# A change to a kernel

A Trainium2 kernel in Tile for eight cores. Each change is traced through the code before it is run; then its result is given, and at the end why.

## The inputs

From the reference program:

~~~python
D_MODEL = 1024
BATCH = 1
SEQ = 256
DEPTH = 2
N_HEADS = 16
N_KV_HEADS = 4
HEAD_DIM = D_MODEL // N_HEADS
KV_GROUP = N_HEADS // N_KV_HEADS
QKV_DIM = (N_HEADS + 2 * N_KV_HEADS) * HEAD_DIM
SCALE = HEAD_DIM ** -0.5
GRID_W = 64
ROPE_THETA = 10000.0
ROPE_AXIS_DIM = HEAD_DIM // 2
Q_BLOCK = 128
WINDOW = 128
N_MIXERS = 2
N_REL_BUCKETS = 32
REL_MAX_DIST = 128
N_GROUPS = 4
EXPERTS_PER_GROUP = 4
N_EXPERTS = N_GROUPS * EXPERTS_PER_GROUP
TOP_K_IN_GROUP = 2
D_EXPERT = D_MODEL // 2
NORM_EPS = 1e-6
NEG_INF = -1e30
kernel_name = 'hybrid_axial_window_gqa_hier_moe_encoder'
_drawn_inputs = setup_float32
def setup_float32(seed: int = 0) -> dict:
    key = jax.random.key(0)
    ks = jax.random.split(key, 16)
    f32 = jnp.float32
    nrm = lambda k, shape, scale: jax.random.normal(k, shape, f32) * scale
    return {
        'x': nrm(ks[0], (BATCH, SEQ, D_MODEL), 1.0),
        'ln_mix': 1.0 + nrm(ks[1], (DEPTH, D_MODEL), 0.02),
        'w_qkv': nrm(ks[2], (DEPTH, D_MODEL, QKV_DIM), D_MODEL ** -0.5),
        'q_norm': 1.0 + nrm(ks[3], (DEPTH, HEAD_DIM), 0.02),
        'k_norm': 1.0 + nrm(ks[4], (DEPTH, HEAD_DIM), 0.02),
        'w_o': nrm(ks[5], (DEPTH, N_HEADS * HEAD_DIM, D_MODEL), (N_HEADS * HEAD_DIM) ** -0.5),
        'rel_bias': nrm(ks[6], (N_HEADS, N_REL_BUCKETS), 0.5),
        'sinks': nrm(ks[7], (DEPTH // N_MIXERS, N_HEADS), 0.5),
        'ln_ffn': 1.0 + nrm(ks[8], (DEPTH, D_MODEL), 0.02),
        'w_group': nrm(ks[9], (DEPTH, D_MODEL, N_GROUPS), D_MODEL ** -0.5),
        'w_expert': nrm(ks[10], (DEPTH, D_MODEL, N_EXPERTS), D_MODEL ** -0.5),
        'w1': nrm(ks[11], (DEPTH, N_EXPERTS, D_MODEL, D_EXPERT), D_MODEL ** -0.5),
        'w3': nrm(ks[12], (DEPTH, N_EXPERTS, D_MODEL, D_EXPERT), D_MODEL ** -0.5),
        'w2': nrm(ks[13], (DEPTH, N_EXPERTS, D_EXPERT, D_MODEL), D_EXPERT ** -0.5),
    }
def setup_float32(seed=0):
    import zlib
    import numpy as np
    out = dict(_drawn_inputs(seed))
    spreads = {}
    factors = {'ln_mix': 8.0, 'q_norm': 3.485, 'k_norm': 8.0, 'sinks': 8.0}
    for name, (base, spread) in spreads.items():
        noise = np.random.default_rng([zlib.crc32(name.encode()), seed]).standard_normal(out[name].shape)
        drawn = base * np.exp(spread * noise) if base else spread * noise
        out[name] = __import__('jax').numpy.asarray(drawn.astype(out[name].dtype))
    for name, factor in factors.items():
        out[name] = (out[name] * factor).astype(out[name].dtype)
    return out
def setup_inputs():
    return {k: jnp.asarray(v).astype(jnp.bfloat16) for k, v in setup_float32(0).items()}
~~~

## The kernel

This version passes the check below. Parts that the changes do not touch are left out, as marked.

~~~python
import math
import numpy as np
import ml_dtypes
import concourse.bass as bass
from concourse import mybir
F32 = mybir.dt.float32
F16 = mybir.dt.float16
BF = mybir.dt.bfloat16
ACT = mybir.ActivationFunctionType
ALU = mybir.AluOpType
AX = mybir.AxisListType
GROUPS = [list(range(8))]
W_START, W_QKV, W_QKV2, W_NORM, W_NORM2, W_SOFT, W_WO, W_WO2, W_ROUTE, W_SLOT, W_SUM, W_SUM2 = 5, 1, 5, 1, 1, 6, 2, 1, 6, 3, 4, 5
DEPTH = 4
A_END, B_END = (8, 9), (13, 15)
APART = 2.0**83
C = 64
SHARD8 = ("core_a", "core_b", "hbm")
def input_shard_spec():
    return {
        "x": (None, SHARD8, None),
        "rel_bias": (SHARD8, None),
        "sinks": (None, SHARD8),
        "w1": (None, SHARD8, None, None),
        "w3": (None, SHARD8, None, None),
        "w2": (None, SHARD8, None, None),
    }
def _t5_bucket(rel):
    nb, max_exact = 16, 8
    ret = np.where(rel > 0, nb, 0)
    n = np.abs(rel)
    large = max_exact + (
        np.log(np.maximum(n, 1).astype(np.float32) / np.float32(max_exact))
        / np.float32(math.log(128 / max_exact))
        * np.float32(nb - max_exact)
    ).astype(np.int32)
    large = np.minimum(large, nb - 1)
    return ret + np.where(n < max_exact, n, large)
def _constants():
# ... lines 40 to 44 left out
    rotm[rot, p] = 1.0
    block = (p[:, None] // 64 == p[None, :] // 64).astype(np.float32)
    pos = np.arange(256)
    row, col = pos // 64, pos % 64
    fr = 10000.0 ** (-(np.arange(16, dtype=np.float32) * 2.0 / 32.0))
    ar, ac = row[:, None] * fr[None], col[:, None] * fr[None]
    cos = np.concatenate([np.cos(ar), np.cos(ar), np.cos(ac), np.cos(ac)], 1).astype(np.float32).T
    sin = np.concatenate([-np.sin(ar), np.sin(ar), -np.sin(ac), np.sin(ac)], 1).astype(np.float32).T
# ... lines 53 to 57 left out
    perm[p, 32 * jj + 16 * T + q] = 1.0
    upper = (p[:, None] <= p[None, :]).astype(np.float32)
    iota = np.tile(np.arange(1, C + 1, dtype=np.float32), (128, 1))
    rel = np.arange(512) - 255
    onehot = np.zeros((33, 512), np.float32)
    bk = _t5_bucket(rel)
    for u in range(512):
        if abs(rel[u]) <= 128:
            onehot[bk[u], u] = 1.0
        else:
            onehot[32, u] = 1.0
    bc = np.zeros((128, 128), np.float32)
    bc[0:4] = (p // 32)[None, :] == np.arange(4)[:, None]
    t32 = p % 32
    sel = (t32[:, None] == t32[None, :]).astype(np.float32) / 1024
    b16 = np.concatenate([ident, bc, rotm, block, sel, perm, upper, iota, ident[::-1], perm.T], 1).astype(ml_dtypes.bfloat16)
    return f32, onehot.astype(ml_dtypes.bfloat16), b16
def kernel(tc, ins, outs):
# ... lines 76 to 78 left out
    d_one = nc.inline_tensor(conehot, name="k_one")
    d_b16 = nc.inline_tensor(cb16, name="k_b16")
    d_tv = nc.dram_tensor("tv_scratch", [2, 512], BF)
    ET = mybir.EngineType
    with (
        tc.sbuf_pool(name="w", bufs=1) as wp,
        tc.sbuf_pool(name="k", bufs=1) as kp,
        tc.sbuf_pool(name="x", bufs=1) as xp,
        tc.sbuf_pool(name="s", bufs=1) as sp,
        tc.psum_pool(name="ps", bufs=7) as pp,
        tc.psum_pool(name="wps", bufs=1) as wps,
    ):
        def bank(dt=F32, n=512):
            return pp.tile([128, n], dt, name="bank", tag="bank")
        r_hi = xp.tile([128, 8, 256], BF, name="r_hi")
        r_lo = xp.tile([128, 8, 256], BF, name="r_lo")
        r_ss = xp.tile([1, 8, 32], F32, name="r_ss")
        r_o = xp.tile([128, 8, 32], F16, name="r_o")
        r_h = xp.tile([128, 8, 256], BF, name="r_h")
        r_m = xp.tile([128, 2, 2], F16, name="r_m")
        r_c = xp.tile([128, 2, 2], F32, name="r_c")
        r_y = xp.tile([128, 8, 256], F16, name="r_y")
        r_out = xp.tile([128, 8, 256], BF, name="r_out")
        shared = [b[:] for b in (r_hi, r_lo, r_ss, r_o, r_h, r_m, r_c, r_y, r_out)]
        warm_ps = wps.tile([128, 512], F32, name="warm_ps")
        xin = kp.tile([128, 256], BF, name="xin")
        kb = kp.tile([128, 9 * 128 + C], BF, name="kb")
        gvec = kp.tile([16, 128], BF, name="gvec")
        qvec = kp.tile([4, 128], BF, name="qvec")
        wz = kp.tile([128, 512], BF, name="wz")
        nc.vector.memset(wz[:], 1.0)
        xrow = sp.tile([32, 1024], BF, name="xrow", tag="pt")
        gvec2 = kp.tile([16, 128], BF, name="gvec2")
        pid = nc.sync.partition_id()
        kvh = pid // 2
        nc.scalar.dma_start(out=xrow[:], in_=ins["x"][0])
        nc.scalar.dma_start(out=gvec[:], in_=ins["ln_mix"][:, :].rearrange("i (k c) -> (i k) c", c=128))
        nc.scalar.dma_start(out=kb[:, 0:128], in_=d_b16[:, 0:128])
        nc.vector.memset(qvec[:], 0.0)
        for w, u, nm in ((0, 0, "q_norm"), (0, 1, "q_norm"), (1, 0, "k_norm")):
            nc.gpsimd.dma_start(out=qvec[2 * w : 2 * w + 2, 64 * u : 64 * u + 64], in_=ins[nm][:, :])
        nc.scalar.preload_act_table_set("natural_log_exp_and_others")
        idb, bcb, rotb, blockb = (kb[:, 128 * i : 128 * i + 128] for i in range(4))
        flipb = kb[:, 896 + C : 1024 + C]
        wqkv = wp.tile([128, 8, 256], BF, name="wqkv")
        wo = wp.tile([128, 8, 1024], BF, name="wo")
        w1, w3, w2 = [], [], []
        for i in range(2):
            w1.append(wp.tile([128, 2, 8, 512], BF, name=f"w1{i}"))
            w3.append(wp.tile([128, 2, 8, 512], BF, name=f"w3{i}"))
            w2.append(wp.tile([128, 2, 4, 1024], BF, name=f"w2{i}"))
        def load_qkv(i):
            src = ins["w_qkv"][i].rearrange("(k p) c -> p k c", p=128)
            return [
                (wqkv[:, :, 128:192], src[:, :, bass.ds(kvh * 64 + 1024, 64)]),
                (wqkv[:, :, 192:256], src[:, :, bass.ds(kvh * 64 + 1280, 64)]),
                (wqkv[:, 0:4, 0:128], src[:, 0:4, bass.ds(pid * 128, 128)]),
                (wqkv[:, 4:8, 0:128], src[:, 4:8, bass.ds(pid * 128, 128)]),
            ]
        def load_wo(i):
            src = ins["w_o"][i].rearrange("(k p) c -> p k c", p=128)
            return [(wo[:, k, :], src[:, k, :]) for k in range(8)]
        def load_w13(i):
            ls = []
            for e in range(2):
                for wt, nm in ((w1, "w1"), (w3, "w3")):
                    src = ins[nm][i, e].rearrange("(k p) c -> p k c", p=128)
                    ls += [(wt[i][:, e, k : k + 2, :], src[:, k : k + 2, :]) for k in range(0, 8, 2)]
            return ls
        def load_w2(i):
            ls = []
            for m in (0, 2):
                for n in range(2):
                    for e in range(2):
                        src = ins["w2"][i, e].rearrange("(k p) c -> p k c", p=128)
                        cs = slice(512 * n, 512 * n + 512)
                        ls.append((w2[i][:, e, m : m + 2, cs], src[:, m : m + 2, cs]))
            return ls
        def after(inst, dep, why):
            tc.add_manual_dep(
                inst.ins,
                dep.ins.name,
                mybir.DependencyInfo(mybir.DependencyClass.Sync, mybir.DependencyReason.DATA),
                reason=why,
            )
        in_flight = []
        def stream(pieces, dep=None):
            for out, src in pieces:
                d = nc.sync.dma_start(out=out, in_=src)
                if dep is not None:
                    after(d, dep, "weights behind the exchange")
                    dep = None
                if len(in_flight) >= DEPTH:
                    after(d, in_flight[-DEPTH], "few weight loads in flight")
                in_flight.append(d)
        kf = kp.tile([128, 512], F32, name="kf")
        km = kp.tile([128, 640], F32, name="km")
        kh = kp.tile([128, 4 * 128 + C], F16, name="kh")
        grow = kp.tile([4, 2, 256], BF, name="grow")
        sinkb = kp.tile([1, 2], BF, name="sinkb")
        wrb = kp.tile([128, 2, 8, 20], BF, name="wrb")
        rbt = kp.tile([33, 2], BF, name="rbt")
        oneh = kp.tile([33, 512], BF, name="oneh")
        rot32, block32, sel32 = km[:, 0:128], km[:, 128:256], km[:, 256:384]
        ident32, unperm32 = km[:, 384:512], km[:, 512:640]
        cosT, sinT = kf[:, 0:256], kf[:, 256:512]
        perm16, upper16 = kh[:, 0:128], kh[:, 128:256]
        iota16 = kh[:, 256 : 256 + C]
        ident16, ones16 = kh[:, 256 + C : 384 + C], kh[:, 384 + C : 512 + C]
        eps = kp.tile([128, 1], F32, name="eps")
        ones32 = kp.tile([128, 128], F32, name="ones32")
        onesb = kp.tile([1, 128], BF, name="onesb")
        gT = kp.tile([128, 36], F32, name="gT")
        gln = kp.tile([128, 2, 256], F32, name="gln")
        sink = kp.tile([128, 2], F32, name="sink")
        wr = kp.tile([128, 2, 8, 24], F32, name="wr")
        tvs = kp.tile([2, 512], BF, name="tvs")
        biasm = kp.tile([128, 2, 384], BF, name="biasm")
        nc.vector.memset(eps[:], 1e-6)
        def warm(n, cols=512):
            for _ in range(n):
                nc.tensor.matmul(warm_ps[:, 0:cols], wz[:, 0:128], wz[:, 0:cols], start=True, stop=True)
        def router_loads(i):
            nc.gpsimd.dma_start(out=wrb[:, i, :, 0:4], in_=ins["w_group"][i].rearrange("(k p) g -> p k g", p=128))
            nc.gpsimd.dma_start(out=wrb[:, i, :, 4:20], in_=ins["w_expert"][i].rearrange("(k p) g -> p k g", p=128))
        def router_constants(i):
            g = gT[:, 16 + 8 * i : 24 + 8 * i].unsqueeze(2).to_broadcast([128, 8, 20])
            nc.gpsimd.tensor_mul(wr[:, i, :, 0:20], wrb[:, i], g)
            nc.gpsimd.tensor_scalar(wr[:, i, :, 20:24], wr[:, i, :, 0:4], APART, None, op0=ALU.mult)
        def constant_loads():
            nc.gpsimd.dma_start(out=kf[0:64, :], in_=d_f32[0:64, :])
            nc.gpsimd.tensor_copy(out=km[:, 0:384], in_=kb[:, 256:640])
            for j in range(4):
                nc.gpsimd.dma_start(out=xin[32 * j : 32 * j + 32, :], in_=ins["x"][0, :, 256 * j : 256 * j + 256])
            nc.gpsimd.dma_start(out=kb[:, 640 : 896 + C], in_=d_b16[:, 640 : 896 + C])
            nc.gpsimd.tensor_copy(out=kh[:, 0 : 256 + C], in_=kb[:, 640 : 896 + C])
            nc.gpsimd.tensor_copy(out=ident16, in_=idb)
            nc.gpsimd.dma_start(out=grow[:], in_=ins["ln_ffn"][:, :].rearrange("i (j c) -> j i c", j=4))
            router_loads(0)
        def bias_loads():
            nc.gpsimd.dma_start(out=sinkb[:], in_=ins["sinks"][0:1, :])
            with nc.allow_non_contiguous_dma(reason="small"):
                nc.gpsimd.dma_start(out=rbt[0:32, :], in_=ins["rel_bias"][:, :].rearrange("h b -> b h"))
            nc.gpsimd.dma_start(out=oneh[:], in_=d_one[:, :])
        def ffn_constants():
            gp = bank()
            nc.tensor.matmul(gp[:], bcb[0:4], grow[:].rearrange("j v c -> j (v c)"), start=True, stop=True)
            nc.scalar.copy(gln[:].rearrange("p v c -> p (v c)"), gp[:])
        def bias_constants():
            tvp = bank()
            nc.tensor.matmul(tvp[0:2, :], rbt[:], oneh[:], start=True, stop=True)
            nc.scalar.copy(tvs[:], tvp[0:2, :])
            skp = bank()
            nc.tensor.matmul(skp[:, 0:2], onesb[:], sinkb[:], start=True, stop=True)
            nc.scalar.copy(sink[:], skp[:, 0:2])
            nc.gpsimd.dma_start(out=d_tv[:, :], in_=tvs[:])
        def bias_tiles():
            src = bass.AP(tensor=d_tv[:, :].tensor, offset=0, ap=[[1, 128], [512, 2], [1, 384]])
            nc.gpsimd.dma_start(out=biasm[:], in_=src)
        with (
            tc.collective(replica_groups=GROUPS, shared_outs=shared, sems=20) as cc,
            tc.manual_schedule(engines={ET.PE, ET.Activation, ET.DVE, ET.SP, ET.Pool}),
        ):
            sems = iter(cc.sems)
            def send(out_ap, in_ap, **kw):
                s = next(sems)
                inc = cc.remote_dma_broadcast_einops(out_ap, in_ap, remote_sem=s, **kw)
                cc.wait_inc(s, inc, acquire=[out_ap])
            stream(load_qkv(0)[:3])
            nc.scalar.dma_start(out=gvec2[:], in_=ins["ln_ffn"][:, :].rearrange("i (k c) -> (i k) c", c=128))
            nc.vector.memset(ones32[:], 1.0)
            nc.vector.memset(onesb[:], 1.0)
            nc.vector.memset(rbt[:], -1e30)
            nc.vector.memset(ones16, 1.0)
            xres = xin
            xT = None
            nc.gpsimd.tensor_copy(out=ident32, in_=idb)
            warm(W_START)
            xTp = bank(BF, 1024)
            for k in range(8):
                c0 = 128 * (k % 2) + 32 * (k // 2)
                nc.tensor.transpose(xTp[:, c0 : c0 + 32], xrow[:, 128 * k : 128 * k + 128], idb[0:32, 0:32])
            gTp = bank(BF, 1024)
            nc.tensor.transpose(gTp[:, 0:16], gvec[:], idb[0:16, 0:16])
            nc.scalar.copy(gT[:, 0:16], gTp[:, 0:16])
            def evacuate(n, dst, src):
                if n % 2:
                    nc.scalar.copy(dst, src)
                else:
                    nc.vector.tensor_copy(out=dst, in_=src)
            shp = lambda ap: ap.rearrange("p (b j t) -> p b j t", b=2, j=4)
            flat = lambda ap: ap.rearrange("p b j t -> p (b j t)")
            for L in range(2):
                gmix = (
                    gT[:, 8 * L : 8 * L + 8].rearrange("p (j b) -> p b j", b=2).unsqueeze(3).to_broadcast([128, 2, 4, 32])
                )
                hhi = sp.tile([128, 2, 4, 32], BF, name="hhi")
                hlo = sp.tile([128, 2, 4, 32], BF, name="hlo")
                h32 = sp.tile([128, 2, 4, 32], F32, name="h32")
                if L == 0:
                    xT = sp.tile([128, 2, 4, 32], F32, name="xT", bufs=2)
                    hhi_i = nc.vector.tensor_mul(hhi[:], shp(xTp[:, 0:256]), gmix)
                    stream(load_qkv(0)[3:], hhi_i)
                    nc.sync.dma_start(out=kb[:, 128:640], in_=d_b16[:, 128:640])
                    nc.scalar.copy(flat(xT[:]), xTp[:, 0:256])
                else:
                    x2 = sp.tile([128, 2, 4, 32], F32, name="xT", bufs=2)
                    for T in range(2):
                        ts = slice(16 * T, 16 * T + 16)
                        nc.vector.tensor_add(
                            x2[:, :, :, ts], xT[:, :, :, ts], sT[T][:, 0:128].rearrange("p (b j q) -> p b j q", b=2, j=4)
                        )
                        nc.vector.tensor_mul(hhi[:, :, :, ts], x2[:, :, :, ts], gmix[:, :, :, ts])
                    xT = x2
                send(r_hi[:], flat(hhi[:]), repeat="R p f -> S p R f")
                nc.vector.tensor_mul(h32[:], xT[:], gmix)
                nc.vector.tensor_sub(hlo[:], h32[:], hhi[:])
                send(r_lo[:], flat(hlo[:]), repeat="R p f -> S p R f")
                sqx = sp.tile([128, 8, 32], F32, name="sqx")
                nc.scalar.activation(sqx[:].rearrange("p k t -> p (k t)"), flat(xT[:]), ACT.Square)
                ssp = bank()
                for k in range(8):
                    nc.tensor.matmul(ssp[0:1, 0:32], ones32[:, 0:1], sqx[:, k, :], start=k == 0, stop=k == 7)
                ssr = sp.tile([1, 32], F32, name="ssr")
                nc.scalar.copy(ssr[:], ssp[0:1, 0:32])
                send(r_ss[:], ssr[:], repeat="R p f -> S p R f")
                if L == 0:
                    constant_loads()
                    warm(W_QKV)
                else:
                    bias_tiles()
                    nc.gpsimd.dma_start(out=kb[:, 896 + C : 1152 + C], in_=d_b16[:, 896 + C : 1152 + C])
                    router_loads(1)
                    nc.gpsimd.tensor_copy(out=unperm32, in_=kb[:, 1024 + C : 1152 + C])
                    warm(W_QKV2)
                qp, kvp = bank(), bank()
                first_hi = None
                def project(pi, out, cols, ks=range(8)):
                    part = (r_hi, r_lo)[pi]
                    hv = part[:].rearrange("p r (b j t) -> p b j r t", b=2, j=4)
                    first = None
                    for k in ks:
                        mm = nc.tensor.matmul(
                            out[:, 0:256], wqkv[:, k, cols], hv[:, k % 2, k // 2], start=pi == 0 and k == 0, stop=pi == 1 and k == 7
                        )
                        first = first or mm
                    return first
                qcols, kvcols = slice(0, 128), slice(128, 256)
                first_hi = project(0, kvp, kvcols)
                project(0, qp, qcols)
                if L == 0:
                    nc.tensor.transpose(gTp[:, 16:32], gvec2[:], idb[0:16, 0:16])
                    nc.tensor.transpose(gTp[:, 32:36], qvec[:], idb[0:4, 0:4])
                    nc.scalar.copy(gT[:, 16:36], gTp[:, 16:36])
                    nc.vector.tensor_scalar_mul(gT[:, 32:34], gT[:, 32:34], 0.125)
                if L == 0:
                    stream(load_wo(0) + load_w13(0)[: A_END[0]], first_hi)
                else:
                    stream(load_wo(1) + load_w13(1)[: A_END[1]], first_hi)
                if L == 0:
                    nc.scalar.copy(kf[64:128, :], kf[0:64, :])
                er = sp.tile([1, 256], F32, name="er")
                erh = sp.tile([1, 256], BF, name="erh")
                erl = sp.tile([1, 256], BF, name="erl")
                ssf = r_ss[:].rearrange("p r t -> p (r t)")
                nc.vector.tensor_scalar(er[:], ssf, 1e-6 / 16, 64e-12, op0=ALU.mult, op1=ALU.add)
                nc.vector.tensor_copy(out=erh[:], in_=er[:])
                nc.vector.tensor_sub(erl[:], er[:], erh[:])
                s2q, s2k, rvp = bank(), bank(), bank()
                rv = sp.tile([128, 2], F32, name="rv")
                tl = lambda nm, p: sp.tile([128, 256], F32, name=nm, bufs=2)[p, :]
                class Norm:
                    def __init__(self, b):
                        self.p = p = (slice(0, 128), slice(0, 64))[b]
                        self.raw, self.s2 = (qp, kvp)[b][p, 0:256], (s2q, s2k)[b][p, 0:256]
                        self.g = gT[p, 32 + 2 * b + L : 33 + 2 * b + L]
                    def eps(self):
                        nc.tensor.matmul(self.s2, onesb[:, self.p], erh[:], start=True, stop=False)
                        nc.tensor.matmul(self.s2, onesb[:, self.p], erl[:], start=False, stop=False)
                    def square(self):
                        p = self.p
                        self.sq = tl("sq", p)
                        nc.scalar.activation(self.sq, self.raw, ACT.Square)
                        if L == 0:
                            self.t2 = tl("t2", p)
                            nc.vector.scalar_tensor_tensor(self.t2, self.raw, self.g, sinT[p, :], op0=ALU.mult, op1=ALU.mult)
                            if p.stop == 64:
                                self.cosine()
                    def cosine(self):
                        p = self.p
                        self.t1 = tl("t1", p)
                        nc.vector.scalar_tensor_tensor(self.t1, self.raw, self.g, cosT[p, :], op0=ALU.mult, op1=ALU.mult)
                    def sums(self):
                        p = self.p
                        nc.tensor.matmul(self.s2, block32[p, p], self.sq, start=False, stop=True)
                        self.ln = tl("ln", p)
                        nc.scalar.activation(self.ln, self.s2, ACT.Ln, scale=1.0 / 64)
                    def inverse(self):
                        self.rn = tl("rn", self.p)
                        nc.scalar.activation(self.rn, self.ln, ACT.Exp, scale=-0.5)
                    def rope(self):
                        if L == 0:
                            p = self.p
                            self.ro = bank()[p, 0:256]
                            nc.tensor.matmul(self.ro, rot32[p, p], self.t2, start=True, stop=True)
                    def rotate(self):
                        self.u = tl("u", self.p)
                        nc.vector.tensor_add(self.u, self.t1, self.ro)
                    def write(self, dst):
                        if L == 0:
                            nc.vector.tensor_mul(dst, self.u, self.rn)
                        else:
                            nc.vector.scalar_tensor_tensor(dst, self.raw, self.g, self.rn, op0=ALU.mult, op1=ALU.mult)
                qn, kn = Norm(0), Norm(1)
                qt = sp.tile([128, 256], F32, name="qt")
                kt = sp.tile([128, 256], F32, name="kt")
                vs = sp.tile([128, 256], F32, name="vs")
                vt = sp.tile([128, 2, 64], F16, name="vt")
                project(1, kvp, kvcols)
                kn.square()
                nc.vector.tensor_copy(out=vs[64:128, :], in_=kvp[64:128, 0:256])
                project(1, qp, qcols, range(5))
                kn.eps()
                qn.eps()
                project(1, qp, qcols, range(5, 8))
                qn.square()
                kn.sums()
                kn.inverse()
# ... lines 407 to 414 left out
                kn.write(kt[0:64, :])
                nc.scalar.copy(kt[64:128, :], kt[0:64, :])
                if L == 0:
                    qn.rotate()
                qn.write(qt[:])
                sc = [bank() for _ in range(4)]
                if L == 1:
                    for hd in range(2):
                        for i in range(2):
                            nc.tensor.matmul(
                                sc[2 * hd + i][:, 0:256], flipb, biasm[:, hd, 128 * (1 - i) : 128 * (1 - i) + 256],
                                start=True, stop=False, skip_group_check=True,
                            )
                for i in range(2):
                    nc.tensor.matmul(
                        rvp[:, 256 + i : 257 + i], ssf[:, 128 * i : 128 * i + 128], sel32[0:1, 0:1], start=True, stop=True
                    )
                    nc.tensor.transpose(
                        rvp[:, 384 + 64 * i : 448 + 64 * i], vs[64:128, 128 * i : 128 * i + 128], ident32[64:128, 64:128]
                    )
                nc.scalar.activation(rv[:], rvp[:, 256:258], ACT.Ln, bias=eps[:])
                nc.scalar.activation(rv[:], rv[:], ACT.Exp, scale=-0.5)
                for i in range(2):
                    nc.scalar.activation(vt[:, i, :], rvp[:, 384 + 64 * i : 448 + 64 * i], ACT.Copy, scale=rv[:, i : i + 1])
                warm(W_NORM if L == 0 else W_NORM2)
                for i in range(2):
                    for hd in range(2):
                        nc.tensor.matmul(
# ... lines 443 to 445 left out
                            start=L == 0,
                            stop=True,
                            skip_group_check=L == 1,
                        )
                nm = sp.tile([128, 4], F32, name="nm")
                es = sp.tile([128, 4], F32, name="es")
                den = sp.tile([128, 4], F32, name="den")
                pe = sp.tile([128, 4, 256], F16, name="pe")
                dg = sp.tile([128, 4, 128], F16, name="dg")
                pt = sp.tile([128, 2, 2, 2, 128], F16, name="pt")
                ot = sp.tile([128, 8, 32], F16, name="ot")
                ptps = [bank(), bank()]
                op = bank()
                warm(W_SOFT)
                for n in range(4):
                    nc.vector.tensor_reduce(nm[:, n : n + 1], sc[n][:, 0:256], axis=AX.X, op=ALU.max, negate=L == 0)
                    if L == 1 and n != 2:
                        ns = slice(2 if n == 3 else n, n + 1)
                        nc.vector.tensor_scalar(
                            nm[:, ns], nm[:, ns], sink[:, n // 2 : n // 2 + 1], -1.0, op0=ALU.max, op1=ALU.mult
                        )
                if L == 1:
                    nc.vector.tensor_add(
                        es[:].rearrange("p (h i) -> p h i", h=2),
                        nm[:].rearrange("p (h i) -> p h i", h=2),
                        sink[:].unsqueeze(2).to_broadcast([128, 2, 2]),
                    )
                def exps(hd):
                    for n in (2 * hd, 2 * hd + 1):
                        nc.scalar.activation(
                            pe[:, n, :],
                            sc[n][:, 0:256],
                            ACT.Exp,
                            bias=nm[:, n : n + 1],
                            accum_out=den[:, n : n + 1],
                        )
                def transposes(ns):
                    for n in ns:
                        hd, i = n // 2, n % 2
                        nc.vector.tensor_scalar(dg[:, n, :], ident16, den[:, n : n + 1], None, op0=ALU.mult)
                        for b in range(2):
                            nc.tensor.matmul(
                                ptps[2 * hd + b][:, 128 * i : 128 * i + 128],
                                pe[:, n, 128 * b : 128 * b + 128],
                                dg[:, n, :],
                                start=True,
                                stop=True,
                            )
                def inverse(ns):
                    if L == 1:
                        nc.vector.tensor_add(den[:, ns], den[:, ns], es[:, ns])
                    nc.vector.reciprocal(den[:, ns], den[:, ns])
                def copies(hd, engines):
                    for b, copy in enumerate(engines):
                        copy(out=pt[:, b, hd].rearrange("p i q -> p (i q)"), in_=ptps[2 * hd + b][:, 0:256])
# ... lines 501 to 523 left out
                if L == 1:
# ... lines 525 to 527 left out
                    x2 = sp.tile([128, 256], F32, name="xres", bufs=2)
# ... lines 529 to 547 left out
                x2 = sp.tile([128, 256], F32, name="xres", bufs=2)
                nc.vector.tensor_add(x2[:], xres[:], wn[:, 0:256])
                xres = x2
                junk = sp.tile([128, 256], F32, name="junk", tag="sqx")
                ss = sp.tile([128, 1], F32, name="ss")
                nc.scalar.activation(junk[:], xres[:], ACT.Square, accum_out=ss[:])
                xg32 = sp.tile([128, 256], F32, name="xg32")
# ... lines 555 to 559 left out
                xT = sp.tile([128, 2, 4, 32], F32, name="xT", bufs=2)
# ... lines 561 to 563 left out
                rs = sp.tile([128, 1], F32, name="rs")
                nc.scalar.activation(rs[:], sp1[:, 0:1], ACT.Ln, bias=eps[:])
                nc.scalar.activation(rs[:], rs[:], ACT.Exp, scale=-0.5)
                hb = sp.tile([128, 256], BF, name="hb")
# ... lines 568 to 573 left out
                cw = sp.tile([32, 8, 2], F32, name="cw")
                cm = sp.tile([32, 8, 2], F16, name="cm")
                el = sp.tile([32, 16], F32, name="el")
                nc.scalar.copy(el[:], lp[0:32, 4:20])
                gm = sp.tile([32, 1], F32, name="gm")
                nc.vector.reduce_max(gm[:], lp[0:32, 20:24], axis=AX.X)
                em = sp.tile([32, 4, 4], F32, name="em")
# ... lines 581 to 589 left out
                m8 = sp.tile([32, 8], F32, name="m8")
# ... lines 591 to 593 left out
                d16 = sp.tile([32, 16], F32, name="d16")
                nc.vector.tensor_scalar(d16[:], emf, m8[:, 0:1], None, op0=ALU.subtract)
                d4 = sp.tile([32, 4], F32, name="d4")
                nc.vector.tensor_scalar(d4[:], lp[0:32, 20:24], gm[:], 1.0 / APART, op0=ALU.subtract, op1=ALU.mult)
                ex = sp.tile([32, 16], F32, name="ex")
                nc.scalar.activation(ex[:], d16[:], ACT.Exp, scale=rs[0:32])
                ge = sp.tile([32, 4], F32, name="ge")
                gs = sp.tile([32, 1], F32, name="gs")
                nc.scalar.activation(ge[:], d4[:], ACT.Exp, scale=rs[0:32], accum_out=gs[:])
                nc.scalar.preload_act_table_set("silu_and_others")
                ws = sp.tile([32, 16], F32, name="ws")
                dn = sp.tile([32, 1], F32, name="dn")
# ... lines 606 to 617 left out
                psl = sp.tile([128, 2, 2], F16, name="psl")
                nc.vector.tensor_mul(psl[:], pps[:, 0:4].rearrange("p (T e) -> p T e", T=2), r_m[:])
                count = sp.tile([128, 1], mybir.dt.int32, name="count")
                flag = sp.tile([128, 1], mybir.dt.int32, name="flag")
                def onehots():
                    pg = sp.tile([128, 2, 2, C], F16, name="pg", bufs=2)
                    pw = sp.tile([128, 2, 2, C], F16, name="pw", bufs=2)
                    te = lambda ap: ap.rearrange("p T e -> p (T e)").unsqueeze(2).to_broadcast([128, 4, C])
                    tes = lambda ap: ap.rearrange("p T e s -> p (T e) s")
                    nc.vector.tensor_tensor(
                        tes(pg[:]), iota16.unsqueeze(1).to_broadcast([128, 4, C]), te(psl[:]), op=ALU.is_equal
                    )
                    nc.gpsimd.tensor_mul(tes(pw[:]), tes(pg[:]), te(r_c[:]))
                    return pg, pw
                yall = sp.tile([128, 2, 1024], F16, name="yall")
# ... lines 633 to 635 left out
                xg = sp.tile([128, 8, 128], BF, name="xg")
# ... lines 637 to 656 left out
                if L == 1:
# ... lines 658 to 663 left out
                    xp = sp.tile([128, 384], F32, name="xp")
                    nc.vector.tensor_copy(out=xp[0:64, 0:256], in_=xpp[0:64, 0:256])
                    nc.vector.tensor_copy(out=xp[:, 256:384], in_=xpp[:, 256:384])
                pwt = sp.tile([128, 2, 128], F16, name="pwt")
                hid = sp.tile([128, 2, 4, C], BF, name="hid")
                for e, ms in ((0, range(4)), (1, range(2)), (1, range(2, 4))):
# ... lines 670 to 688 left out
                    si = sp.tile([128, 4 * C], F32, name="si", bufs=2)
# ... lines 690 to 710 left out
                with tc.If(full > C):
# ... lines 712 to 721 left out
                    with tc.For_i(1, (full + (C - 1)) // C):
# ... lines 723 to 729 left out
                        pwtr = sp.tile([128, 2, 128], F16, name="pwtr")
                        nc.vector.tensor_copy(out=pwtr[:].rearrange("p T q -> p (T q)"), in_=pwtp[:, 0:256])
                        xgr = sp.tile([128, 8, 128], BF, name="xg")
# ... lines 733 to 746 left out
                        hidr = sp.tile([128, 8, C], BF, name="hid")
                        with tc.For_i(0, 2) as e:
                            with tc.For_i(0, 4) as m:
# ... lines 750 to 759 left out
                                si = sp.tile([128, 4 * C], F32, name="si", bufs=2)
# ... lines 761 to 764 left out
                        yr = sp.tile([128, 1024], F16, name="yr", tag="pe")
# ... lines 766 to 784 left out
                for T in range(2):
                    ys = sp.tile([128, 1024], F16, name="ys", bufs=2)
# ... lines 787 to 809 left out
                else:
                    xo = sp.tile([128, 256], BF, name="xo")
# ... lines 812 to 833 left out
~~~

## The check

Each version is built for the chip and then run in the instruction-level simulator with its race detector on. The run must end, and the outputs must be finite and agree with the reference within bounds. A version can fail by a data race, a semaphore race, a deadlock, NaN or inf, wrong values, a read of memory that it has not written, or a refusal by the build. The simulator fills memory that was never written with NaN and refuses most reads of bytes that still belong to an earlier tile. Tile gives a tile its slot at its first write; tiles of one tag take their slots in the order in which the code first writes them, while other ready work may be reordered; a deadlock over slots is found when the kernel is built.

## Change 1, to the kernel above

~~~diff
--- before.py
+++ after.py
@@ -10,15 +10,15 @@
 ALU = mybir.AluOpType
 AX = mybir.AxisListType
 GROUPS = [list(range(8))]
-W_START, W_QKV, W_QKV2, W_NORM, W_NORM2, W_SOFT, W_WO, W_WO2, W_ROUTE, W_SLOT, W_SUM, W_SUM2 = 5, 1, 5, 1, 1, 6, 2, 1, 6, 3, 4, 5
+W_START, W_QKV2, W_NORM, W_NORM2, W_SOFT, W_WO, W_WO2, W_ROUTE, W_SLOT, W_SUM, W_SUM2 = 5, 5, 1, 1, 6, 2, 1, 6, 3, 4, 5
 DEPTH = 4
 A_END, B_END = (8, 9), (13, 15)
+KS = (0, 2, 4, 6, 1, 3, 5, 7)
 APART = 2.0**83
 C = 64
 SHARD8 = ("core_a", "core_b", "hbm")
 def input_shard_spec():
     return {
-        "x": (None, SHARD8, None),
         "rel_bias": (SHARD8, None),
         "sinks": (None, SHARD8),
         "w1": (None, SHARD8, None, None),
@@ -107,13 +107,14 @@
         qvec = kp.tile([4, 128], BF, name="qvec")
         wz = kp.tile([128, 512], BF, name="wz")
         nc.vector.memset(wz[:], 1.0)
-        xrow = sp.tile([32, 1024], BF, name="xrow", tag="pt")
+        xnat = sp.tile([128, 2, 1024], BF, name="xnat", tag="yall")
+        nc.sync.dma_start(out=xnat[:, 0], in_=ins["x"][0, 0:128, :])
         gvec2 = kp.tile([16, 128], BF, name="gvec2")
         pid = nc.sync.partition_id()
         kvh = pid // 2
-        nc.scalar.dma_start(out=xrow[:], in_=ins["x"][0])
+        nc.scalar.dma_start(out=kb[:, 0:128], in_=d_b16[:, 0:128])
+        nc.scalar.dma_start(out=xnat[:, 1], in_=ins["x"][0, 128:256, :])
         nc.scalar.dma_start(out=gvec[:], in_=ins["ln_mix"][:, :].rearrange("i (k c) -> (i k) c", c=128))
-        nc.scalar.dma_start(out=kb[:, 0:128], in_=d_b16[:, 0:128])
         nc.vector.memset(qvec[:], 0.0)
         for w, u, nm in ((0, 0, "q_norm"), (0, 1, "q_norm"), (1, 0, "k_norm")):
             nc.gpsimd.dma_start(out=qvec[2 * w : 2 * w + 2, 64 * u : 64 * u + 64], in_=ins[nm][:, :])
@@ -205,12 +206,11 @@
             g = gT[:, 16 + 8 * i : 24 + 8 * i].unsqueeze(2).to_broadcast([128, 8, 20])
             nc.gpsimd.tensor_mul(wr[:, i, :, 0:20], wrb[:, i], g)
             nc.gpsimd.tensor_scalar(wr[:, i, :, 20:24], wr[:, i, :, 0:4], APART, None, op0=ALU.mult)
-        def constant_loads():
+        def constant_loads(first_hi):
             nc.gpsimd.dma_start(out=kf[0:64, :], in_=d_f32[0:64, :])
             nc.gpsimd.tensor_copy(out=km[:, 0:384], in_=kb[:, 256:640])
-            for j in range(4):
-                nc.gpsimd.dma_start(out=xin[32 * j : 32 * j + 32, :], in_=ins["x"][0, :, 256 * j : 256 * j + 256])
-            nc.gpsimd.dma_start(out=kb[:, 640 : 896 + C], in_=d_b16[:, 640 : 896 + C])
+            d = nc.gpsimd.dma_start(out=kb[:, 640 : 896 + C], in_=d_b16[:, 640 : 896 + C])
+            after(d, first_hi, "constants behind the first weights")
             nc.gpsimd.tensor_copy(out=kh[:, 0 : 256 + C], in_=kb[:, 640 : 896 + C])
             nc.gpsimd.tensor_copy(out=ident16, in_=idb)
             nc.gpsimd.dma_start(out=grow[:], in_=ins["ln_ffn"][:, :].rearrange("i (j c) -> j i c", j=4))
@@ -236,7 +236,7 @@
             src = bass.AP(tensor=d_tv[:, :].tensor, offset=0, ap=[[1, 128], [512, 2], [1, 384]])
             nc.gpsimd.dma_start(out=biasm[:], in_=src)
         with (
-            tc.collective(replica_groups=GROUPS, shared_outs=shared, sems=20) as cc,
+            tc.collective(replica_groups=GROUPS, shared_outs=shared, sems=17) as cc,
             tc.manual_schedule(engines={ET.PE, ET.Activation, ET.DVE, ET.SP, ET.Pool}),
         ):
             sems = iter(cc.sems)
@@ -244,7 +244,12 @@
                 s = next(sems)
                 inc = cc.remote_dma_broadcast_einops(out_ap, in_ap, remote_sem=s, **kw)
                 cc.wait_inc(s, inc, acquire=[out_ap])
-            stream(load_qkv(0)[:3])
+            stream(load_qkv(0))
+            nc.sync.dma_start(out=kb[:, 128:640], in_=d_b16[:, 128:640])
+            for j in range(4):
+                nc.sync.dma_start(
+                    out=xin[32 * j : 32 * j + 32, :], in_=ins["x"][0, bass.ds(pid * 32, 32), 256 * j : 256 * j + 256]
+                )
             nc.scalar.dma_start(out=gvec2[:], in_=ins["ln_ffn"][:, :].rearrange("i (k c) -> (i k) c", c=128))
             nc.vector.memset(ones32[:], 1.0)
             nc.vector.memset(onesb[:], 1.0)
@@ -254,13 +259,17 @@
             xT = None
             nc.gpsimd.tensor_copy(out=ident32, in_=idb)
             warm(W_START)
-            xTp = bank(BF, 1024)
+            gTp = bank(BF, 1024)
+            xTp = [bank(BF, 1024) for _ in range(4)]
+            def transposes_x(i, k):
+                c0 = 256 * (k % 2) + 128 * i
+                nc.tensor.transpose(xTp[k // 2][:, c0 : c0 + 128], xnat[:, i, 128 * k : 128 * k + 128], idb)
             for k in range(8):
-                c0 = 128 * (k % 2) + 32 * (k // 2)
-                nc.tensor.transpose(xTp[:, c0 : c0 + 32], xrow[:, 128 * k : 128 * k + 128], idb[0:32, 0:32])
-            gTp = bank(BF, 1024)
+                transposes_x(0, k)
             nc.tensor.transpose(gTp[:, 0:16], gvec[:], idb[0:16, 0:16])
             nc.scalar.copy(gT[:, 0:16], gTp[:, 0:16])
+            for k in range(8):
+                transposes_x(1, k)
             def evacuate(n, dst, src):
                 if n % 2:
                     nc.scalar.copy(dst, src)
@@ -269,19 +278,27 @@
             shp = lambda ap: ap.rearrange("p (b j t) -> p b j t", b=2, j=4)
             flat = lambda ap: ap.rearrange("p b j t -> p (b j t)")
             for L in range(2):
-                gmix = (
-                    gT[:, 8 * L : 8 * L + 8].rearrange("p (j b) -> p b j", b=2).unsqueeze(3).to_broadcast([128, 2, 4, 32])
-                )
-                hhi = sp.tile([128, 2, 4, 32], BF, name="hhi")
-                hlo = sp.tile([128, 2, 4, 32], BF, name="hlo")
-                h32 = sp.tile([128, 2, 4, 32], F32, name="h32")
-                if L == 0:
-                    xT = sp.tile([128, 2, 4, 32], F32, name="xT", bufs=2)
-                    hhi_i = nc.vector.tensor_mul(hhi[:], shp(xTp[:, 0:256]), gmix)
-                    stream(load_qkv(0)[3:], hhi_i)
-                    nc.sync.dma_start(out=kb[:, 128:640], in_=d_b16[:, 128:640])
-                    nc.scalar.copy(flat(xT[:]), xTp[:, 0:256])
+                if L == 0:
+                    ssn = sp.tile([128, 2], F32, name="ssn")
+                    for i in range(2):
+                        junk = sp.tile([128, 1024], BF, name="sqj", tag="xg")
+                        nc.vector.scalar_tensor_tensor(
+                            junk[:], xnat[:, i], 1.0, xnat[:, i], op0=ALU.mult, op1=ALU.mult, accum_out=ssn[:, i : i + 1]
+                        )
+                    h_hi = [sp.tile([128, 4, 256], BF, name=f"h_hi{i}", tag="ys", bufs=2) for i in range(2)]
+                    h_lo = [sp.tile([128, 4, 256], BF, name=f"h_lo{i}", tag=("pe", "pt")[i]) for i in range(2)]
+                    for k in KS:
+                        src = xTp[k // 2][:, 256 * (k % 2) : 256 * (k % 2) + 256]
+                        nc.scalar.activation(h_hi[k // 4][:, k % 4], src, ACT.Copy, scale=gT[:, k : k + 1])
+                        nc.vector.scalar_tensor_tensor(
+                            h_lo[k // 4][:, k % 4], src, gT[:, k : k + 1], h_hi[k // 4][:, k % 4], op0=ALU.mult, op1=ALU.subtract
+                        )
+                    moving = lambda pi, k: (h_hi, h_lo)[pi][k // 4][:, k % 4]
                 else:
+                    gmix = gT[:, 8:16].rearrange("p (j b) -> p b j", b=2).unsqueeze(3).to_broadcast([128, 2, 4, 32])
+                    hhi = sp.tile([128, 2, 4, 32], BF, name="hhi")
+                    hlo = sp.tile([128, 2, 4, 32], BF, name="hlo")
+                    h32 = sp.tile([128, 2, 4, 32], F32, name="h32")
                     x2 = sp.tile([128, 2, 4, 32], F32, name="xT", bufs=2)
                     for T in range(2):
                         ts = slice(16 * T, 16 * T + 16)
@@ -290,41 +307,39 @@
                         )
                         nc.vector.tensor_mul(hhi[:, :, :, ts], x2[:, :, :, ts], gmix[:, :, :, ts])
                     xT = x2
-                send(r_hi[:], flat(hhi[:]), repeat="R p f -> S p R f")
-                nc.vector.tensor_mul(h32[:], xT[:], gmix)
-                nc.vector.tensor_sub(hlo[:], h32[:], hhi[:])
-                send(r_lo[:], flat(hlo[:]), repeat="R p f -> S p R f")
-                sqx = sp.tile([128, 8, 32], F32, name="sqx")
-                nc.scalar.activation(sqx[:].rearrange("p k t -> p (k t)"), flat(xT[:]), ACT.Square)
-                ssp = bank()
-                for k in range(8):
-                    nc.tensor.matmul(ssp[0:1, 0:32], ones32[:, 0:1], sqx[:, k, :], start=k == 0, stop=k == 7)
-                ssr = sp.tile([1, 32], F32, name="ssr")
-                nc.scalar.copy(ssr[:], ssp[0:1, 0:32])
-                send(r_ss[:], ssr[:], repeat="R p f -> S p R f")
-                if L == 0:
-                    constant_loads()
-                    warm(W_QKV)
-                else:
+                    send(r_hi[:], flat(hhi[:]), repeat="R p f -> S p R f")
+                    nc.vector.tensor_mul(h32[:], xT[:], gmix)
+                    nc.vector.tensor_sub(hlo[:], h32[:], hhi[:])
+                    send(r_lo[:], flat(hlo[:]), repeat="R p f -> S p R f")
+                    sqx = sp.tile([128, 8, 32], F32, name="sqx")
+                    nc.scalar.activation(sqx[:].rearrange("p k t -> p (k t)"), flat(xT[:]), ACT.Square)
+                    ssp = bank()
+                    for k in range(8):
+                        nc.tensor.matmul(ssp[0:1, 0:32], ones32[:, 0:1], sqx[:, k, :], start=k == 0, stop=k == 7)
+                    ssr = sp.tile([1, 32], F32, name="ssr")
+                    nc.scalar.copy(ssr[:], ssp[0:1, 0:32])
+                    send(r_ss[:], ssr[:], repeat="R p f -> S p R f")
                     bias_tiles()
                     nc.gpsimd.dma_start(out=kb[:, 896 + C : 1152 + C], in_=d_b16[:, 896 + C : 1152 + C])
                     router_loads(1)
                     nc.gpsimd.tensor_copy(out=unperm32, in_=kb[:, 1024 + C : 1152 + C])
                     warm(W_QKV2)
+                    hv = [r[:].rearrange("p r (b j t) -> p b j r t", b=2, j=4) for r in (r_hi, r_lo)]
+                    moving = lambda pi, k: hv[pi][:, k % 2, k // 2]
                 qp, kvp = bank(), bank()
                 first_hi = None
-                def project(pi, out, cols, ks=range(8)):
-                    part = (r_hi, r_lo)[pi]
-                    hv = part[:].rearrange("p r (b j t) -> p b j r t", b=2, j=4)
+                def project(pi, out, cols, ks=KS):
                     first = None
                     for k in ks:
                         mm = nc.tensor.matmul(
-                            out[:, 0:256], wqkv[:, k, cols], hv[:, k % 2, k // 2], start=pi == 0 and k == 0, stop=pi == 1 and k == 7
+                            out[:, 0:256], wqkv[:, k, cols], moving(pi, k), start=pi == 0 and k == 0, stop=pi == 1 and k == 7
                         )
                         first = first or mm
                     return first
                 qcols, kvcols = slice(0, 128), slice(128, 256)
                 first_hi = project(0, kvp, kvcols)
+                if L == 0:
+                    constant_loads(first_hi)
                 project(0, qp, qcols)
                 if L == 0:
                     nc.tensor.transpose(gTp[:, 16:32], gvec2[:], idb[0:16, 0:16])
@@ -340,11 +355,16 @@
                 er = sp.tile([1, 256], F32, name="er")
                 erh = sp.tile([1, 256], BF, name="erh")
                 erl = sp.tile([1, 256], BF, name="erl")
-                ssf = r_ss[:].rearrange("p r t -> p (r t)")
+                s2q, s2k, rvp = bank(), bank(), bank()
+                if L == 0:
+                    for i in range(2):
+                        nc.tensor.transpose(rvp[0:1, 128 * i : 128 * i + 128], ssn[:, i : i + 1], ident32)
+                    ssf = rvp[0:1, 0:256]
+                else:
+                    ssf = r_ss[:].rearrange("p r t -> p (r t)")
                 nc.vector.tensor_scalar(er[:], ssf, 1e-6 / 16, 64e-12, op0=ALU.mult, op1=ALU.add)
                 nc.vector.tensor_copy(out=erh[:], in_=er[:])
                 nc.vector.tensor_sub(erl[:], er[:], erh[:])
-                s2q, s2k, rvp = bank(), bank(), bank()
                 rv = sp.tile([128, 2], F32, name="rv")
                 tl = lambda nm, p: sp.tile([128, 256], F32, name=nm, bufs=2)[p, :]
                 class Norm:
@@ -397,10 +417,10 @@
                 project(1, kvp, kvcols)
                 kn.square()
                 nc.vector.tensor_copy(out=vs[64:128, :], in_=kvp[64:128, 0:256])
-                project(1, qp, qcols, range(5))
+                project(1, qp, qcols, KS[:5])
                 kn.eps()
                 qn.eps()
-                project(1, qp, qcols, range(5, 8))
+                project(1, qp, qcols, KS[5:])
                 qn.square()
                 kn.sums()
                 kn.inverse()
@@ -426,13 +446,17 @@
                                 start=True, stop=False, skip_group_check=True,
                             )
                 for i in range(2):
-                    nc.tensor.matmul(
-                        rvp[:, 256 + i : 257 + i], ssf[:, 128 * i : 128 * i + 128], sel32[0:1, 0:1], start=True, stop=True
-                    )
+                    if L == 1:
+                        nc.tensor.matmul(
+                            rvp[:, 256 + i : 257 + i], ssf[:, 128 * i : 128 * i + 128], sel32[0:1, 0:1], start=True, stop=True
+                        )
                     nc.tensor.transpose(
                         rvp[:, 384 + 64 * i : 448 + 64 * i], vs[64:128, 128 * i : 128 * i + 128], ident32[64:128, 64:128]
                     )
-                nc.scalar.activation(rv[:], rvp[:, 256:258], ACT.Ln, bias=eps[:])
+                if L == 0:
+                    nc.scalar.activation(rv[:], ssn[:], ACT.Ln, bias=eps[:], scale=1.0 / 1024)
+                else:
+                    nc.scalar.activation(rv[:], rvp[:, 256:258], ACT.Ln, bias=eps[:])
                 nc.scalar.activation(rv[:], rv[:], ACT.Exp, scale=-0.5)
                 for i in range(2):
                     nc.scalar.activation(vt[:, i, :], rvp[:, 384 + 64 * i : 448 + 64 * i], ACT.Copy, scale=rv[:, i : i + 1])
~~~

### Trace

1. The diff in order.
 - Constants: `W_QKV` goes, `KS` is added, and `x` loses its shard entry.
 - Start: `xnat` (tag `yall`) replaces `xrow` (tag `pt`), with one load on SP and one on ACT; the `kb[:, 0:128]` load moves up.
 - `constant_loads(first_hi)`: the `xin` loads leave; one load gains a dependency.
 - `sems=20` becomes 17. All four `wqkv` pieces, `kb[:, 128:640]` and `xin` are now issued from SP.
 - `gTp` and four `xTp` banks; 16 full transposes.
 - Layer 0: `ssn`, `sqj` (tag `xg`), `h_hi` (tag `ys`), `h_lo` (tags `pe`, `pt`); three sends become layer 1 only.
 - `project` uses `moving` and `KS`; `rvp` is written earlier, and `ssf` and `rv` come from `ssn` in layer 0.

2. Input shape. Without its shard entry, `ins["x"]` is [1, 256, 1024] on each core. `xnat[:, 0]` takes rows 0..127 and `xnat[:, 1]` rows 128..255, each [128, 1024]. Does `xin` still hold the core's own tokens? `bass.ds(pid * 32, 32)` gives rows 0..31 for pid 0, 96..127 for pid 3, 224..255 for pid 7. The four trips put columns 0, 256, 512, 768 on partitions 0, 32, 64, 96, as the old lines did from the shard. `pid` comes from `nc.sync`, and these loads issue on `nc.sync`. Weights selected by `pid * 128` pair with `rel_bias` sharded by `SHARD8`, so shard number and `pid` agree.

3. Transposes. For i=0, k=0, `c0`=0 in bank `xTp[0]`; k=1 gives 256; i=1, k=7 gives 256+128=384 in `xTp[3]`, ending at 512 of 1024 bf16. Columns of one k are therefore 256 tokens in natural order. Input, identity and output are bf16, with even unit-step runs, which meets the Trainium skill's PSUM condition for two-byte transposes to land in place. `idb` is the `kb[:, 0:128]` load.

4. Scaling by the norm gain. `gT[:, k:k+1]` for k=0..7 is row k of `(i k)` at i=0, hence `ln_mix[0]` channels 128k..128k+127. `h_hi[k // 4][:, k % 4]` gets slot 0 of tile 0 for k=0, slot 2 of tile 0 for k=2, slot 3 of tile 1 for k=7. All eight are written, and `moving` reads the same indices. `h_lo` is `src * g - h_hi`, the same high/low split as before. Its inputs are one PSUM tensor and one SBUF tensor, which VectorE allows; ACT `Copy` with a per-partition scale is also how `vt` is formed.

5. Can ACT and DVE meet in one bank? The Trainium skill's PSUM page says even two reads from different engines collide in a bank and quadrant. DVE for k=0 reads bank 0 only after ACT wrote `h_hi` for k=0. ACT then goes on to banks 1, 2, 3 and returns to bank 0 at k=1, which could overlap a late DVE read of k=0. Both go through the tile `xTp[0]`, and Tile serializes same-bank pairs of two engines within a tensor. DVE k=1 needs ACT k=1, so the chain is acyclic.

6. Sum of squares. `scalar_tensor_tensor` forms (x*1)*x with `accum_out=ssn[:, i:i+1]` in float32; `junk` is bf16 but never read. Whether this form accumulates by addition is not spelled out in the printed lines; a sum is the natural reading, and a small risk remains. Both inputs start at partition 0, so no quadrant mismatch arises. The second `sqj` takes the one `xg` slot after the first is released, both on DVE in order.

7. Use of `ssn`. Each transpose of [128, 1] float32 against `ident32` gives `rvp[0:1, 128*i : 128*i+128]`, so columns 0..255 are tokens 0..255. `ident32` is written by the early Pool copy from `idb`. DVE reads this one PSUM operand for `er`. For `rv`, `scale=1.0 / 1024` replaces the `sel32[0:1, 0:1]` factor, which is 1/1024, and `eps` is memset earlier. Column i still holds tokens 128i+p, matching the `vt` transposes. No accumulation group shares `rvp`, and later writes are at 384..511, so their `first_mm` clearing harms nothing.

8. Accumulation flags with `KS`. Pass 0 starts at k=0, the first entry, with `start` true; pass 1 ends at k=7, the last, with `stop` true. `KS[:5]` is 0, 2, 4, 6, 1 and `KS[5:]` is 3, 5, 7; all eight appear once. `qp` and `kvp` are separate banks, and layer 1 multiplies the same pairs in another order.

9. Bank slots, seven in tag `bank`. First writes are `xTp` 0..3, `gTp`, `kvp`, `qp`: all seven. `rvp` needs one back. The `xTp` readers are the `h_hi` and `h_lo` loops, which need neither `kvp` nor `rvp`, so four slots return. `rvp`, `s2k`, `s2q` and one rope bank fit there; the second rope bank takes `gTp`'s after the `gT[:, 16:36]` copy, which precedes it. The score banks can take `kvp` and `qp` after their DVE reads; even if one waits on `rvp`, its last reader is the `vt` activation, placed before the scores and independent of them. No cycle appears.

10. Queue cycles. The Pool load with `after(d, first_hi, ...)` waits for a PE matmul. That matmul needs `wqkv` (SP), `h_hi` (ACT) and `gT` (ACT). None needs a Pool instruction after that load; the `ident32` copy is earlier. The `km` copy sits before the blocked load and needs `kb[:, 256:640]` from SP. SP's `stream(load_qkv(0))` has exactly four pieces, so `DEPTH` imposes no wait among them; `load_wo` then waits on `first_hi` as before.

11. Tags and bytes. `xnat` and `yall` are 4096 bytes per partition. `h_hi` and `ys`, `h_lo` and `pe` or `pt`, and `sqj` and `xg` are each 2048. Lifetimes: `project(1, ...)` finishes with `h_lo` before scores exist, so `pe` and `pt` can follow; `ys`, `xg` and `yall` come later still. New standing space is `ssn` alone, so growth is small.

12. Exchanges. Three layer-0 `send` calls went, each taking one `next(sems)`: 20-3=17. Each removed send carried its own `wait_inc`, which went too. `r_hi`, `r_lo` and `r_ss` now get one remote write, in layer 1, and are read only there after their acquires. There is no earlier reader to overwrite. Other buffers keep their sends.

13. Names. `W_QKV`'s only printed use is removed. `gmix`, `x2`, `hhi` and the rest are defined under layer 1 where read. `xT` is `None` in layer 0 until the later `xT` tile; a use in left-out lines before it cannot be checked, and no printed line has one.

14. Weighing: no certain fault follows. The riskiest new accesses are the ACT and DVE reads of each `xTp` bank, ordered by the `h_hi` dependency and Tile's same-tensor bank tracking, and the early `rvp` allocation, closed by the release of `xTp`. The accumulator form in step 6 leaves the residual doubt. The forecast is that the version passes.

Verdict before the run: it passes the check (chance of passing: 80 in 100).

### Result

The version passed the check.

## Why change 1 passed

A near version was refused by the build:

~~~text
ValueError: Not enough space for pool "s" with 52.28125 kb per partition, max_allocated=0 in MemoryType.SB. There was 50.375 kb per partition left
Pool allocated at kernel.py:96
~~~

From that version to this one:

~~~diff
--- before.py
+++ after.py
@@ -14,4 +14,5 @@
 DEPTH = 4
 A_END, B_END = (8, 9), (13, 15)
+KS = (0, 2, 4, 6, 1, 3, 5, 7)
 APART = 2.0**83
 C = 64
@@ -281,5 +282,5 @@
                     ssn = sp.tile([128, 2], F32, name="ssn")
                     for i in range(2):
-                        junk = sp.tile([128, 1024], BF, name="sqj")
+                        junk = sp.tile([128, 1024], BF, name="sqj", tag="xg")
                         nc.vector.scalar_tensor_tensor(
                             junk[:], xnat[:, i], 1.0, xnat[:, i], op0=ALU.mult, op1=ALU.mult, accum_out=ssn[:, i : i + 1]
@@ -287,5 +288,5 @@
                     h_hi = [sp.tile([128, 4, 256], BF, name=f"h_hi{i}", tag="ys", bufs=2) for i in range(2)]
                     h_lo = [sp.tile([128, 4, 256], BF, name=f"h_lo{i}", tag=("pe", "pt")[i]) for i in range(2)]
-                    for k in range(8):
+                    for k in KS:
                         src = xTp[k // 2][:, 256 * (k % 2) : 256 * (k % 2) + 256]
                         nc.scalar.activation(h_hi[k // 4][:, k % 4], src, ACT.Copy, scale=gT[:, k : k + 1])
@@ -328,5 +329,5 @@
                 qp, kvp = bank(), bank()
                 first_hi = None
-                def project(pi, out, cols, ks=range(8)):
+                def project(pi, out, cols, ks=KS):
                     first = None
                     for k in ks:
@@ -417,8 +418,8 @@
                 kn.square()
                 nc.vector.tensor_copy(out=vs[64:128, :], in_=kvp[64:128, 0:256])
-                project(1, qp, qcols, range(5))
+                project(1, qp, qcols, KS[:5])
                 kn.eps()
                 qn.eps()
-                project(1, qp, qcols, range(5, 8))
+                project(1, qp, qcols, KS[5:])
                 qn.square()
                 kn.sums()
~~~

The version holds narrowly in SBUF space. The near version's build message says pool "s" wanted 52.28125 kb per partition with 50.375 kb left, an excess of 1.90625 kb.

Of the lines that differ, the only one that changes the space is the scratch tile of the squares; the others change the order of k. Under its own tag, `name="sqj"` is [128, 1024] in BF, 2048 bytes or 2 kb per partition. With `tag="xg"` it shares the slot of `xg`, [128, 8, 128] in BF, also 2048 bytes. Same-tag tiles share slots sized to the largest tile, a rule of the Tile language, so the pool drops to 50.28125 kb and fits with 0.09375 kb, 96 bytes, to spare. That sum is derived from the message; the message itself gives no breakdown.

The sharing is safe in time: `junk` is never read, and `xg` is written only later. The other large new tiles also reuse tags of equal size: `xnat` on `yall` at 4096 bytes, `h_hi` on `ys`, and `h_lo` on `pe` and `pt`, 2048 bytes each. Only `ssn`, 8 bytes of data, opens a new tag.

The changed order also keeps its flags: `KS` begins with 0, where `start` is set, and ends with 7, where `stop` is set. The build refusal shows nothing about that order.

On a chip. No chip run of this version is shown, and a pass in the simulator leaves that open.

The trace in hindsight. The forecast was right. Step 11 decided it: it counted 4096 and 2048 bytes on existing tags and found `ssn` the sole new standing space. It formed no pool total, so the 96-byte margin was not seen.

The doubt in step 6, whether `accum_out` of `scalar_tensor_tensor` sums, was a guess that the pass settles for the simulator only. Step 13 rested on left-out lines for uses of `xT` in layer 0; the pass settles that none broke the build or the values in this run.

To carry over. When a change adds scratch tiles to a nearly full SBUF pool, list which new tiles open a tag of their own and check that each tile put on a shared tag is no larger than that tag's slot and that no more of the tag's tiles are live at once than its `bufs`.
